# A change to a kernel

A Trainium2 kernel in raw Bass. Each change is traced through the code before it is run; then its result is given, and at the end why.

## The inputs

From the reference program:

~~~python
D_MODEL = 1024
BATCH = 1
SEQ = 128
DEPTH = 2
DEC_BATCH = 1
DEC_SEQ = 512
PAST_LEN = 128
GRID_W = 64
Q_BLOCK = 128
EPS = 1e-6
ROPE_THETA = 10000.0
N_MLA = (DEPTH + 1) // 2
N_GQA = DEPTH // 2
MLA_HEADS = 16
MLA_NOPE = 64
MLA_ROPE = 32
MLA_V = 64
Q_LORA = 384
KV_LORA = 256
KV_DIM = KV_LORA + MLA_ROPE
MLA_SCALE = 1.0 / math.sqrt(MLA_NOPE + MLA_ROPE)
GQA_HEADS = 16
GQA_KV_HEADS = 4
GQA_GROUP = GQA_HEADS // GQA_KV_HEADS
GQA_HEAD_DIM = 64
GQA_SCALE = 1.0 / math.sqrt(GQA_HEAD_DIM)
N_GROUPS = 4
EXPERTS_PER_GROUP = 4
N_EXPERTS = N_GROUPS * EXPERTS_PER_GROUP
TOP_K = 2
EXPERT_FF = 256
kernel_name = "hybrid_mla_gqa_hmoe_diffusion_step"
_drawn_inputs = setup_inputs
def setup_inputs(seed: int = 0) -> dict:
    key = jax.random.key(seed)
    ks = iter(jax.random.split(key, 40))
    f32 = jnp.float32
    D = D_MODEL
    def nrm(shape, scale):
        return scale * jax.random.normal(next(ks), shape, f32)
    def gain(shape):
        return 1.0 + 0.05 * jax.random.normal(next(ks), shape, f32)
    return {
        "x_prompt": nrm((BATCH, SEQ, D), 1.0),
        "x_sample": nrm((DEC_BATCH, DEC_SEQ, D), 1.0),
        "cache_mla": nrm((DEC_BATCH, N_MLA, PAST_LEN, KV_DIM), 1.0),
        "cache_gqa": nrm((DEC_BATCH, N_GQA, PAST_LEN, 2, GQA_KV_HEADS, GQA_HEAD_DIM), 1.0),
        "c": nrm((DEC_BATCH, D), 1.0),
        "c_ctx": nrm((D,), 1.0),
        "ada_w": nrm((DEPTH, D, 6 * D), 0.5 * D ** -0.5),
        "ada_b": nrm((DEPTH, 6 * D), 0.01),
        "norm_mix": gain((DEPTH, D)),
        "norm_ffn": gain((DEPTH, D)),
        "mla_w_dq": nrm((N_MLA, D, Q_LORA), D ** -0.5),
        "mla_q_norm": gain((N_MLA, Q_LORA)),
        "mla_w_uq": nrm((N_MLA, Q_LORA, MLA_HEADS * (MLA_NOPE + MLA_ROPE)), Q_LORA ** -0.5),
        "mla_w_dkv": nrm((N_MLA, D, KV_DIM), D ** -0.5),
        "mla_kv_norm": gain((N_MLA, KV_LORA)),
        "mla_w_uk": nrm((N_MLA, KV_LORA, MLA_HEADS, MLA_NOPE), KV_LORA ** -0.5),
        "mla_w_uv": nrm((N_MLA, KV_LORA, MLA_HEADS, MLA_V), KV_LORA ** -0.5),
        "mla_w_o": nrm((N_MLA, MLA_HEADS * MLA_V, D), (MLA_HEADS * MLA_V) ** -0.5),
        "gqa_w_qkv": nrm((N_GQA, D, (GQA_HEADS + 2 * GQA_KV_HEADS) * GQA_HEAD_DIM), D ** -0.5),
        "gqa_q_norm": gain((N_GQA, GQA_HEAD_DIM)),
        "gqa_k_norm": gain((N_GQA, GQA_HEAD_DIM)),
        "gqa_w_o": nrm((N_GQA, GQA_HEADS * GQA_HEAD_DIM, D), (GQA_HEADS * GQA_HEAD_DIM) ** -0.5),
        "moe_w_group": nrm((DEPTH, D, N_GROUPS), D ** -0.5),
        "moe_b_group": nrm((DEPTH, N_GROUPS), 0.01),
        "moe_w_expert": nrm((DEPTH, D, N_EXPERTS), D ** -0.5),
        "moe_b_expert": nrm((DEPTH, N_EXPERTS), 0.01),
        "moe_w_gate": nrm((DEPTH, N_EXPERTS, D, EXPERT_FF), D ** -0.5),
        "moe_w_up": nrm((DEPTH, N_EXPERTS, D, EXPERT_FF), D ** -0.5),
        "moe_w_down": nrm((DEPTH, N_EXPERTS, EXPERT_FF, D), EXPERT_FF ** -0.5),
        "final_norm": gain((D,)),
    }
def setup_inputs(seed=0):
    import zlib
    import numpy as np
    out = dict(_drawn_inputs(seed))
    spreads = {}
    factors = {'cache_mla': 4.451,
     'cache_gqa': 5.08,
     'ada_b': 3.662,
     'mla_q_norm': 8.0,
     'gqa_q_norm': 8.0,
     'moe_b_group': 5.744,
     'moe_b_expert': 8.0}
    for name, (base, spread) in spreads.items():
        noise = np.random.default_rng([zlib.crc32(name.encode()), seed]).standard_normal(out[name].shape)
        drawn = base * np.exp(spread * noise) if base else spread * noise
        out[name] = __import__('jax').numpy.asarray(drawn.astype(out[name].dtype))
    for name, factor in factors.items():
        out[name] = (out[name] * factor).astype(out[name].dtype)
    return out
~~~

## The kernel

This version passes the check below. Parts that the changes do not touch are left out, as marked.

~~~python
from contextlib import ExitStack
import numpy as np
import concourse.bass as bass
from concourse import mybir
F32 = mybir.dt.float32
I32 = mybir.dt.int32
ALU = mybir.AluOpType
ACT = mybir.ActivationFunctionType
AX = mybir.AxisListType
ds = bass.ds
P = 128
D = 1024
KD = D // P
NTILE = 5
LAT = NTILE - 1
NKEYT = 6
KEYS = NKEYT * P
LKEYS = 5 * P
EPS = 1e-6
HEADS = 16
PAIR = HEADS // 2
NOPE, ROPE, VD = 64, 32, 64
QD = NOPE + ROPE
QL, KVL = 384, 256
KV = KVL + ROPE
KVH, HD = 4, 64
# ... lines 27 to 30 left out
TOK = NTILE * P
PAIRS = 2 * TOK
SLOT_TILES = (PAIRS - NE) // P + NE
# ... lines 34 to 38 left out
BANK = 512
SLOT = 4096
NSLOT = 4
HALF_SLOT = SLOT // 2
PER_PAIR = 2 * NTILE
# ... lines 44 to 51 stand in the diff
ADA_START = 6
ADA_ITEMS = [(0, a, min(AW, 2 * D - a)) for a in range(0, 2 * D, AW)] + [(0, a, min(AW, 6 * D - a)) for a in range(2 * D, 6 * D, AW)]
ADA_0 = len(ADA_ITEMS)
ADA_ITEMS += [(1, a, AW) for a in range(0, 6 * D, AW)]
ADA_ALL = len(ADA_ITEMS)
ADA_OFF = [D * sum(w for _, _, w in ADA_ITEMS[:j]) for j in range(ADA_ALL + 1)]
ADA_PART = {(0, 1): ADA_0, (1, 0): ADA_0 + 6, (1, 1): ADA_ALL}
ADA_FROM = (ADA_START, 8, 10, 12, 15, ADA_0)
ADA_SLOT = (0, 1, 2, 3, 5, 6, 4, 0, 1, 2, 3, 4, 0, 1, 2, 0, 1)
PART_ROWS = ((0, 2 * KD), (2 * KD, 6 * KD))
KCH, QCH = KEYS // 2, TOK // 2
MAKES = ("k", "k", "q", "q", "q", "q")
# ... lines 64 to 70 stand in the diff
ROUNDS = (SLOT_TILES - RING_N - 1) // RING_N
LOOPED = RING_N * ROUNDS
# ... lines 73 to 82 left out
C_TT = C_R4 + NG
# ... lines 84 to 96 left out
STATS = {"mix0": (0, 0), "ffn0": (1, 5), "mix1": (2, 10), "ffn1": (3, 14), "end": (4, 19)}
VB_COND, VB_QN, VB_BIAS, VB_GAIN, VB_END = 0, 16, 19, 35, 43
# ... lines 99 to 102 left out
def split(ap, a):
    return ap.rearrange("p (a b) -> p a b", a=a)
# ... lines 105 to 108 left out
G_KEYS = LKEYS // 2 + P
# ... lines 110 to 118 left out
def program(nc, ctx, A, O):
    def sb(name, cols, dt=F32):
        return ctx.enter_context(nc.sbuf_tensor(name, [P, cols], dt))
# ... lines 122 to 124 left out
    def S(name, layer=None):
        key = name if layer is None else f"{name}_{layer}"
        if key not in sems:
            sems[key] = ctx.enter_context(nc.semaphore(key))
        return sems[key]
# ... lines 130 to 141 left out
    hst, hsum, hinv = sb("hst", HEADS), sb("hsum", HEADS), sb("hinv", HEADS)
# ... lines 143 to 148 left out
    ps = ctx.enter_context(nc.psum_tensor("ps", [P, 8 * BANK], F32))
# ... lines 150 to 153 left out
    def bank(b, n=BANK, at=0):
        return ps[:, b * BANK + at:b * BANK + at + n]
    def ring(at, n):
        return arena[:, at:at + n]
    def ar(at, n):
        return arena[:, RING + at:RING + at + n]
# ... lines 160 to 169 left out
    m_V, m_kT, m_qT = ar(0, NKEYT * D), ar(6144, 4 * KEYS), ar(9216, 4 * TOK)
    m_ckvT, m_qlT = ar(11776, 2 * KEYS), ar(13312, 3 * TOK)
    g_qT, g_V, g_kT = ar(0, HEADS * TOK), ar(10240, NKEYT * NK), ar(15872, KVH * G_KEYS)
    g_turn = ar(13824, 4 * LAT * HD)
    g_qk, g_a, g_b, g_cache = ar(17664, 2 * (NQ + NK)), ar(20224, NQ + NK), ar(21504, NQ + NK), ar(14848, NK)
# ... lines 175 to 193 stand in the diff
    vecb = modg[:, 0:P]
    e_h, e_hT, e_junk, e_r, e_row = ar(0, NTILE * D), ar(6144, 2 * D), ar(8192, D), ar(9216, 1024), ar(11776, 4 * D)
    e_LT = ar(10816, P)
    e_first = [ar(5120 + t * FED * P, FED * P) if t < LAT else ar(10944, FED * P) for t in range(NTILE)]
    gate_m, norm_row = ar(11776, 2 * D), ar(13824, D)
# ... lines 199 to 210 left out
    def step(s):
        m, r = divmod(s, PER_PAIR)
# ... lines 213 to 225 stand in the diff
        return split(W_PT[half][h % 2], NB)[:, :, at * P:(at + 1) * P]
    PV0 = PAIR * NTILE
# ... lines 228 to 230 left out
    def scores(s, keys):
        at = (s % 2) * 2 * BANK
        return split(ps[:, at:at + 2 * BANK], 2)[:, :, 0:keys // 2] if keys > P else split(ps[:, at:at + keys], 1)
    def g_keys_of(j):
        if j == NKEYT - 1:
            return ((0, LKEYS // 2, P, 0),)
        half = LKEYS // 2
        if (j + 1) * P <= half:
            return ((0, j * P, P, 0),)
# ... lines 240 to 245 stand in the diff
        at = m * TOK + it * P
        return oT[l][:, at:at + n * P]
    def ada_bank(j):
        return bank(6 + j % 2 if j < ADA_0 else 7, ADA_ITEMS[j][2])
# ... lines 250 to 258 left out
    def ada_in(l, m):
        return [ADA_0 + 2 * m, ADA_0 + 2 * m + 1] if l == 0 else []
# ... lines 261 to 282 left out
    def slot_of(name):
        kind, s, _ = place[name]
        return (gu_slot if kind == "gu" else dn_slot)[s]
    def landed(name):
        kind, s, _ = place[name]
# ... lines 288 to 309 left out
    def _(sp):
# ... lines 311 to 329 left out
        def experts(l):
# ... lines 331 to 340 left out
            for e in range(NE - RING_N):
                end = end_of(e)
                sp.wait_ge(S("gu_done", l), end)
                load_gu(l, e + RING_N)
                if e:
                    end = end_of(e - 1)
                    sp.wait_ge(S("y_done", l), end)
                    load_dn(l, e + RING_N - 1)
            end = end_of(NE - RING_N - 1)
# ... lines 350 to 381 left out
        for b in range(3):
# ... lines 383 to 385 left out
            if b < 2:
                end = end_of(NE - RING_N + b)
# ... lines 388 to 401 left out
    def _(pool):
# ... lines 403 to 441 left out
    def _(act):
# ... lines 443 to 449 left out
        def square(t, junk):
            act.activation(junk, xt(t), ACT.Square, accum_out=ssq[:, t:t + 1]).then_inc(S("squared"), 1)
            act.drain()
        def root(name, a, b, batch=0):
# ... lines 454 to 456 left out
        def mod_out(j):
# ... lines 458 to 464 left out
            act.activation(raw, ada_bank(j), ACT.Copy).then_inc(S("ada_out"), 1)
            if j >= ADA_START:
                act.wait_ge(S("ada_out"), j + 1)
# ... lines 468 to 490 left out
        def scale(l, t):
            if t == 0:
                act.wait_ge(S("weighted"), l + 1)
# ... lines 494 to 530 stand in the diff
                if r == at:
                    mod_out(j)
            if (m, r) == (0, 3):
                mod_fetch(l, 1)
            if (m, r) == (0, 8):
                mod_store(l)
            if (m, r) == (7, 6):
                act.wait_ge(S("mod_stored"), 32 * (l + 1))
                act.wait_ge(S("made"), len(MAKES) * PAIR)
                for v in range(2):
                    for n, c in ((0, 4), (1, 3)):
                        rows_in(e_row[:, (2 * v + n) * D:(2 * v + n + 1) * D], l, c, v, S("rows_e"))
                act.wait_ge(S("pool_cleared"), 1)
                act.dma_start(split(rw[:], KD)[:, :, NE:NR], A["moe_w_group"][l].rearrange("(k p) n -> p k n", p=P))\
                    .then_inc(S("router_landed"), 16)
                act.dma_start(split(rw[:], KD)[:, :, 0:NE], A["moe_w_expert"][l].rearrange("(k p) n -> p k n", p=P))\
                    .then_inc(S("router_landed"), 16)
        def experts(l):
            def hT_out(t):
# ... lines 550 to 552 left out
                if t == LAT:
                    act.wait_ge(S("half_turned"), l + 1)
                    act.activation(hT[:, 0:BANK], bank(0), ACT.Copy).then_inc(S("half_hT"), 1)
                    act.wait_ge(S("h_turned"), NTILE * l + t + 1)
                    act.activation(hT[:, BANK:D], bank(1), ACT.Copy).then_inc(S("hT_out"), 1)
                else:
                    act.wait_ge(S("h_turned"), NTILE * l + t + 1)
                    act.activation(hT, ps[:, 0:D], ACT.Copy).then_inc(S("hT_out"), 1)
            def parts_out(t):
                act.wait_ge(S("logits_part"), NTILE * l + t + 1)
                act.activation(e_LT, bank(2, P), ACT.Copy).then_inc(S("parts_out"), 1)
            act.wait_ge(S("pv_done"), wide_done(PAIR - 1, HALF[1]) if l else PV0)
# ... lines 565 to 568 left out
            for t in range(NTILE + 2):
# ... lines 570 to 576 left out
                if t == LAT:
                    act.wait_ge(S("half_out"), l + 1)
                    act.activation(e_junk[:, 0:BANK], xt(LAT)[:, 0:BANK], ACT.Square, accum_out=ssq_half[:])
                    act.wait_ge(S("mix_out"), NTILE * (l + 1))
                    act.activation(e_junk[:, BANK:D], xt(LAT)[:, BANK:D], ACT.Square, accum_out=ssq[:, LAT:NTILE]).then_inc(S("squared"), 1)
# ... lines 582 to 585 left out
            act.activation(r_ex, r_sh, ACT.Exp).then_inc(S("r_exp"), 1)
# ... lines 587 to 613 left out
            for x in range(FED):
                act.activation(split(e_xsT[:, nth(x, D)][:, BANK:D], KD // 2), split(ps[:, 6 * BANK:8 * BANK], KD // 2)[:, :, x * P:(x + 1) * P],
                               ACT.Copy).then_inc(S("first_half"), 1)
# ... lines 617 to 649 left out
        def turned_m(t):
            j = t if t > 0 else 5 if t == 0 else 0
            act.wait_ge(S("turned", 0), t + 2)
            if t >= 0:
                for m in range(3):
                    act.activation(m_qlT[:, m * TOK + t * P:m * TOK + (t + 1) * P], bank(4, P, m * P), ACT.Identity,
                                   scale=colb[:, VB_QN + m:VB_QN + m + 1])
# ... lines 657 to 661 left out
        for t in range(NTILE):
# ... lines 663 to 666 left out
            act.activation(m_junk[:, QL:QL + KVL], bank(3, KVL), ACT.Square, accum_out=pst[:, 1:2]).then_inc(S("proj_squared", 0), 1)
# ... lines 668 to 678 left out
        def values_out(j):
            act.wait_ge(S("v_made"), j + 1)
            act.activation(m_V[:, j * D:(j + 1) * D], ps[:, 0:2 * BANK], ACT.Copy).then_inc(S("v_even"), 1)
        for c in range(2):
# ... lines 683 to 689 stand in the diff
            square(t, e_junk)
        scale(0, 0)
        scale(0, 1)
# ... lines 693 to 702 left out
        def turned_g(t):
            j = t if t > 0 else 5 if t == 0 else 0
            act.wait_ge(S("turned", 1), t + 2)
# ... lines 706 to 714 left out
        def squares_g(t, a, b):
            act.wait_ge(S("heads_out"), t + 1 + (t == LAT and a == 0))
            act.activation(qk_work(t, 0, a, b), qk_cols(t, a, b), ACT.Square).then_inc(S("proj_squared", 1), 1)
# ... lines 718 to 723 left out
        for t in range(LAT):
            act.wait_ge(S("projected"), NTILE + t + 1)
            if t >= 2:
                act.wait_ge(S("turned", 1), t)
            heads_out(t, 0, HEADS + KVH).then_inc(S("heads_out"), 1)
            j = t if t > 0 else 5
            act.activation(g_V[:, j * NK:(j + 1) * NK], bank(4, NK, NK), ACT.Copy).then_inc(S("proj_out", 1), 1)
            if t:
                act.wait_ge(S("qk_ready"), t)
# ... lines 733 to 736 left out
            if t == 0:
                act.wait_ge(S("qk_ready"), 1)
                act.dma_start(O[3][0, 0, :, 0].rearrange("t h d -> t (h d)"), g_qk[:, NQ:NQ + NK]).then_inc(S("state_stored"), 16)
                act.wait_ge(S("proj_out", 1), 1)
                act.dma_start(O[3][0, 0, :, 1].rearrange("t h d -> t (h d)"), g_V[:, 5 * NK:6 * NK]).then_inc(S("state_stored"), 16)
# ... lines 742 to 749 left out
        act.activation(g_V[:, LAT * NK:(LAT + 1) * NK], bank(4, NK, NK), ACT.Copy).then_inc(S("proj_out", 1), 1)
# ... lines 751 to 755 left out
        turned_g(LAT)
# ... lines 757 to 763 stand in the diff
            scale(1, t)
        for t in range(NTILE):
            act.wait_ge(S("combined", 1), t + 1)
            b = sum_bank(t)
            act.activation(e_junk, ps[:, b * BANK:(b + 2) * BANK], ACT.Square, accum_out=ssq[:, t:t + 1]).then_inc(S("squared"), 1)
# ... lines 769 to 773 left out
    def _(dve):
        def settle():
            dve.drain()
# ... lines 777 to 804 left out
        def row_stats(name, a, b, batch=0):
            phase, first = STATS[name]
            dve.wait_ge(S("squared"), NTILE * phase + b)
            nc.vector.tensor_scalar(st[:, a:b], ssq[:, a:b], 1.0 / D, EPS, ALU.mult, ALU.add).then_inc(S("mean"), 1)
            dve.wait_ge(S("root"), first + batch + 1)
# ... lines 810 to 828 left out
        def residual(l, it):
            dve.wait_ge(S("mixed"), NTILE * l + it + 1)
            b = mix_bank(it)
            v = 0 if it == 0 else 1
            mix = ps[:, b * BANK:(b + 2) * BANK]
            nc.vector.tensor_tensor(mix, mix, gate_a[:, v * D:(v + 1) * D], ALU.mult)
            settle()
# ... lines 836 to 872 stand in the diff
            nc.vector.tensor_copy(m_kT[0:NOPE, at:at + KCH], bank(7, KCH)[NOPE:P]).then_inc(S("made_out"), 1)
# ... lines 874 to 879 left out
        def hook(l, m, r):
            if l == 0 and m + 1 < PAIR and r in MAKE_AT:
                i = MAKE_AT.index(r)
                if i < 2:
                    key_out(m + 1, i)
                else:
                    query_out(m + 1, i - 2)
            if l == 0 and m and r == 4:
                if m == PAIR - 1:
                    dve.wait_ge(S("table_zeroed"), 16 * ZEROINGS)
# ... lines 890 to 913 stand in the diff
            if t == 0:
# ... lines 915 to 923 left out
            if t >= 2:
                dve.wait_ge(S("turned", 0), t)
# ... lines 926 to 948 left out
        def scale_g(t, n, a, b):
# ... lines 950 to 953 left out
            nc.vector.tensor_scalar(pst[:, 20 + a:20 + b], pst[:, a:b], 1.0 / HD, EPS, ALU.mult, ALU.add).then_inc(S("proj_mean"), 1)
# ... lines 955 to 959 left out
        def times(t, i, a, b):
            at = (2 * i + (a >= HEADS)) * LAT * HD + (t - 1) * HD
            nc.vector.tensor_tensor(split(qk_work(t, i, a, b), b - a), split(qk_cols(t, a, b), b - a),
                                    bmid(g_turn[:, at:at + HD], b - a), ALU.mult)
        def rope_g(t, a, b):
            n = (b - a) * HD // 2
            out = split(qk_cols(t, a, b), n)
            rope(out[..., 0], out[..., 1], split(qk_work(t, 0, a, b), n), split(qk_work(t, 1, a, b), n)).then_inc(S("qk_ready"), 1)
            settle()
        def post_g(t):
# ... lines 970 to 978 left out
            if t == 0:
                q, k = qk_cols(0, 0, HEADS), qk_cols(0, HEADS, ALL_HEADS)
                nc.vector.tensor_tensor(split(q, HEADS), split(q, HEADS), bmid(qkn_row[:, 0:HD], HEADS), ALU.mult)
                nc.vector.tensor_tensor(split(k, KVH), split(k, KVH), bmid(qkn_row[:, HD:2 * HD], KVH), ALU.mult).then_inc(S("qk_ready"), 1)
# ... lines 983 to 1007 left out
        def values_out(j):
            dve.wait_ge(S("v_made"), j + 1)
            nc.vector.tensor_copy(m_V[:, j * D:(j + 1) * D], ps[:, 2 * BANK:4 * BANK]).then_inc(S("v_odd"), 1)
# ... lines 1011 to 1016 left out
        values_out(3)
# ... lines 1018 to 1024 stand in the diff
        T_LG, T_SC, T_M, T_MX, T_O = (R_FREE + k for k in (0, NR, 2 * NR, 2 * NR + G5, 2 * NR + 2 * G5))
# ... lines 1026 to 1074 left out
        def routing(l, first_result):
# ... lines 1076 to 1081 left out
            begin, move, step, more = new(NE), new(NE), new(NE), new(2)
# ... lines 1083 to 1096 left out
            index = const[:, C_TT:C_TT + TT]
# ... lines 1098 to 1134 left out
        def experts(l):
# ... lines 1136 to 1164 left out
            phase, first = STATS[f"ffn{l}"]
# ... lines 1166 to 1195 left out
            for x in range(FED):
                nc.vector.tensor_copy(split(e_xsT[:, nth(x, D)][:, 0:BANK], KD // 2),
                                      split(ps[:, 4 * BANK:6 * BANK], KD // 2)[:, :, x * P:(x + 1) * P]).then_inc(S("xsT_ready", l), 1)
# ... lines 1199 to 1245 left out
        mod_cols(1, 1)
        row_stats("mix1", 2, LAT, 2)
# ... lines 1248 to 1254 stand in the diff
        combine(1, 1)
        for t in range(NTILE):
# ... lines 1257 to 1260 left out
    def _(pe):
        mm = nc.tensor.matmul
        def turn(out, in_, rows=P):
            return nc.tensor.transpose(out, in_, ident[0:rows, 0:rows])
        pe.wait_ge(S("first_inputs"), 16 * len(first_inputs))
        turn(bank(4, VB_END), vecb[0:VB_END], VB_END).then_inc(S("cols_turned"), 1)
        def ada(j):
            c = cond[:].rearrange("p (v k) -> p k v", v=2)
            pe.wait_ge(*ada_landed(j))
            if 2 <= j < ADA_0:
                pe.wait_ge(S("ada_out"), j - 1)
# ... lines 1272 to 1277 left out
        def turn_mods(l):
            pe.wait_ge(S("mod_ready"), 2 * l)
            turn(bank(4 - l, MODC), modt[0:MODC, :], MODC).then_inc(S("mod_turned"), 1)
# ... lines 1281 to 1306 left out
        def mix(l, it, part):
            if it == 0 and part == 0:
                pe.wait_ge(S("wo_landed", l), 64)
                pe.wait_ge(S("oT_latent"), PAIR + l * 2 * PAIR)
                pe.wait_ge(S("oT_prompt"), (l + 1) * PAIR)
                pe.wait_ge(S("pt_ready"), (l + 1) * STEPS)
            if it >= 2 and part == 0:
                pe.wait_ge(S("mix_out"), l * NTILE + it - 1)
            half, ks = part // 2, range(KD // 2 * (part % 2), KD // 2 * (part % 2 + 1))
            w = split((w_wo0, w_wo1)[half], KD)
            for k in ks:
                last = mm(bank(mix_bank(it) + half), oT_block(l, k, it), w[:, k], start=k == 0, stop=k == KD - 1)
            if part == 1 and it == LAT:
# ... lines 1320 to 1340 stand in the diff
                    for odd in range(2):
# ... lines 1342 to 1397 stand in the diff
            l, at, w = ADA_ITEMS[j]
            for a in range(0, w, P):
                k = (at + a) // P
                last = mm(bank(4, MODC)[:, k::2 * KD], mod_raw[j % 2][:, a:a + P], const[:, C_PS:C_PS + 2], start=True, stop=True)
# ... lines 1402 to 1409 left out
        def turn_keys_m(t):
            j = t if t > 0 else 5 if t == 0 else 0
            if t >= 0:
                pe.wait_ge(S("proj_out", 0), t + 1)
                pe.wait_ge(S("turned_out", 0), t + 1)
                for m in range(3):
                    turn(bank(4, P, m * P), m_ql[:, (t % 2) * QL + m * P:(t % 2) * QL + (m + 1) * P])
            key = m_key[:, j * KV:(j + 1) * KV]
# ... lines 1418 to 1426 stand in the diff
                pe.wait_ge(S("qk_ready"), t + 1)
                pe.wait_ge(S("turned_out", 1), t + 1)
                if t < LAT:
                    turn_queries_g(t, 5)
                k = qk_cols(t, HEADS, HEADS + KVH)
# ... lines 1432 to 1436 left out
            last.then_inc(S("turned", 1), 1)
# ... lines 1438 to 1454 left out
        pe.wait_ge(S("ada_out"), ADA_0)
# ... lines 1456 to 1477 left out
        for i in range(len(MAKES)):
            if i == 1:
                pe.wait_ge(S("turned_out", 0), NKEYT)
# ... lines 1481 to 1487 left out
        def score_m(s):
            m, it, h, keys = step(s)
            if s == 0:
                pe.wait_ge(S("v_even"), NKEYT // 2)
                pe.wait_ge(S("v_odd"), NKEYT // 2)
# ... lines 1493 to 1495 left out
            first, w = (5 * P, P) if keys == P else (0, keys // 2)
            at = (h % 4) * TOK + it * P
            for c in range(keys // w):
# ... lines 1499 to 1516 stand in the diff
                if t:
                    pe.wait_ge(S("hT_out"), NTILE * l + t)
# ... lines 1519 to 1536 left out
            def logits(t):
                pe.wait_ge(S("parts_out"), NTILE * l + t + 1)
                mm(bank(2, NR, P), e_LT, const[:, C_SEL:C_SEL + NR], start=True, stop=True).then_inc(S("logits"), 1)
            def rank(t):
# ... lines 1541 to 1546 left out
                if t == NTILE - 1:
                    mm(bank(0, NE), ones, before, start=True, stop=False)
                    mm(bank(0, NE), ones, M, start=False, stop=True).then_inc(S("counted"), 1)
# ... lines 1550 to 1653 left out
            for k in range(1, SLOT_TILES - LOOPED):
                u, more = LOOPED + k, k + 1 < SLOT_TILES - LOOPED
# ... lines 1656 to 1662 left out
                planned_down(R * RING_N + k, u, plan_of, not more)
        experts(0)
        def of_slot(name):
            return slot_of((name, 1, 0)), BANK, (landed((name, 1, 0)), place[(name, 1, 0)][2])
        projection(1, (of_slot("qkv0"), of_slot("qkv1"), of_slot("qkv2")), turn_keys_g, S("proj_out", 1))
# ... lines 1668 to 1675 stand in the diff
                half = slice(HD * c, HD * (c + 1))
                last = mm(scores(s, keys)[:, c], g_qT[half, q:q + P], g_kT[half, at:at + w], start=True, stop=True)
            return last
        def last_sums():
            def part(t, rows, first):
# ... lines 1681 to 1687 left out
            for t in range(NTILE):
                pe.wait_ge(S("gated"), t + 1)
                part(t, e_g[t][:, 0:D], False).then_inc(S("combined", 1), 1)
# ... lines 1691 to 1697 stand in the diff
    c = np.zeros((P, C_END), np.float32)
# ... lines 1699 to 1709 left out
        for f, at in ((np.cos, at_c), (np.sin, at_s)):
# ... lines 1711 to 1740 left out
def kernel(**inputs):
# ... lines 1742 to 1748 left out
    for l in range(2):
        gain = {1: a["norm_mix"][l].reshape(KD, P), 4: a["norm_ffn"][l].reshape(KD, P)}
        for v in range(2):
            for c in range(6):
                bias = a["ada_b"][l].reshape(6, KD, P)[c]
# ... lines 1754 to 1758 left out
    turned = uq[:, :, NOPE:].reshape(QL, HEADS, ROPE // 2, 2)[..., ::-1].reshape(QL, HEADS, ROPE)
# ... lines 1760 to 1778 left out
~~~

## The check

Each version is built for the chip and then run in the instruction-level simulator with its race detector on. The run must end, and the outputs must be finite and agree with the reference within bounds. A version can fail by a data race, a semaphore race, a deadlock, NaN or inf, wrong values, a read of memory that it has not written, or a refusal by the build. The simulator fills memory that was never written with NaN and refuses most reads of bytes that still belong to an earlier tile.

## Change 1, to the kernel above

~~~diff
--- before.py
+++ after.py
@@ -44,8 +44,10 @@
 STEPS = PAIR * PER_PAIR
 NB = LKEYS // P
 QW = 2 * P
-HALF_AT, CTX_AT = (8, 13), 10
-HALF_OUT, CTX_OUT = (13, 18), 11
+GROUPS = PAIR * NTILE
+CTX_AT = 4
+UNITS_AT = ((0, 5, 0, 3), (0, 6, 3, NB), (1, 7, 0, 3), (1, 8, 3, NB))
+LAST_GROUP = GROUPS + 4
 ADA_G = 4
 ADA_Q = P // ADA_G
 AW = 384
@@ -64,7 +66,7 @@
 MAKE_AT = (0, 1, 3, 6, 7, 8)
 ADA_AT = (2, 9)
 PROMPT_AT = 4
-Q_ROPE_AT, Q_TURN_AT, Q_OUT_AT = (0, 1, 2), 5, ((5, 6), (6, 7))
+Q_TURN_AT = (2, NTILE + 1)
 NQ, NK = HEADS * HD, KVH * HD
 SCALE = (QD ** -0.5, HD ** -0.5)
 RING_N = 3
@@ -175,19 +177,22 @@
     g_last, g_last_a, g_last_b = (ar(22784 + k * (NQ + NK), NQ + NK) for k in range(3))
     def qk_cols(t, a, b):
         return g_last[:, a * HD:b * HD] if t == LAT else g_qk[:, (t % 2) * (NQ + NK) + a * HD:(t % 2) * (NQ + NK) + b * HD]
-    def last_query(half, odd):
-        return (split(g_qT[half * HD:(half + 1) * HD], HEADS)[:, odd::2, LAT * P:NTILE * P],
-                split(ps[odd * HD:(odd + 1) * HD, 6 * BANK:8 * BANK], 8))
+    def last_query(batch, half, odd):
+        n = HEADS // 2
+        b = (7, 5)[batch]
+        return (split(g_qT[half * HD:(half + 1) * HD], HEADS)[:, batch * n + odd:(batch + 1) * n:2, LAT * P:NTILE * P],
+                split(ps[odd * HD:(odd + 1) * HD, b * BANK:(b + 1) * BANK], n // 2))
     def qk_work(t, i, a, b):
         if t == LAT and a >= HEADS:
             return ar(26624 + i * NK, NK)[:, (a - HEADS) * HD:(b - HEADS) * HD]
         return ((g_a, g_b), (g_last_a, g_last_b))[t == LAT][i][:, a * HD:b * HD]
     xn = [lambda t, o=o: ar(o + (t % 2) * D, D) for o in (21120, 23040)]
     hT = [lambda t, o=o: ar(o + (2 + t % 2) * D, D) for o in (21120, 23040)]
-    Pb = (ar(17280, 2 * LKEYS), ar(17664, 2 * LKEYS))
+    Pb = ar(17280, 2 * LKEYS)
     PT = ar(18560, 4 * LKEYS)
     W_PT = ((ar(18944, NB * QW), ar(18944 + NB * QW, NB * QW)), (ring(12288, NB * QW), ring(12288 + NB * QW, NB * QW)))
     W_PP = ring(12288 + 2 * NB * QW, 2 * P)
+    G_P = (ar(17664, LKEYS), ar(17664 + LKEYS, LKEYS), ring(15104, LKEYS), ring(15104 + LKEYS, LKEYS))
     oT = (ar(21120, PAIR * TOK), ar(21504, PAIR * TOK))
     mod_raw = (ar(26624, AW), ar(26624 + AW, AW))
     modg, zeros = ar(27392, ADA_G * P), ar(25216, D)
@@ -213,13 +218,14 @@
         it, odd = divmod(r, 2)
         return m, it, 2 * m + odd, P if it == 0 else LKEYS
     def pbuf(l, s, n):
-        return Pb[l][:, (s % 2) * LKEYS:(s % 2) * LKEYS + n]
+        return G_P[s % 4][:, 0:n] if l else Pb[:, (s % 2) * LKEYS:(s % 2) * LKEYS + n]
+    def turned_at(s):
+        keys = step(s)[3]
+        return 4 * BANK if s % 2 == 0 else 6 * BANK if keys == P else 6 * BANK - P
     def ptbuf(s, n):
         return PT[:, (s % 4) * LKEYS:(s % 4) * LKEYS + n]
-    def pt_out(l, s):
+    def pt_out_g(s):
         m, it, h, keys = step(s)
-        if l == 0:
-            return ptbuf(s, keys)
         if it == 0:
             return W_PP[:, (h % 2) * P:(h % 2 + 1) * P]
         half, at = divmod(it - 1, 2)
@@ -240,6 +246,8 @@
         if j * P >= half:
             return ((1, j * P - half, P, 0),)
         return ((0, j * P, half - j * P, 0), (1, 0, (j + 1) * P - half, half - j * P))
+    def half_bank(half):
+        return bank(7, QW, half * QW)
     def oT_out(it):
         return bank(7, P) if it == 0 else bank(6, P, (it - 1) * P)
     def oT_block(l, m, it, n=1):
@@ -494,37 +502,46 @@
             act.wait_ge(gathered(t, 0), gathers(l, t) if t else 16 * (l + 1))
             a = e_g[t][:, 0:D]
             act.activation(a, a, ACT.Copy, scale=w_pair[:, t:t + 1]).then_inc(S("scaled"), 1)
-        def heads(l, hook):
-            g = l * STEPS
+        def exp(l, s):
+            keys, b = step(s)[3], s % HEADS
+            act.wait_ge(S("max_ready"), l * STEPS + s + 1)
+            act.activation(split(pbuf(l, s, keys), 2 if keys > P else 1), scores(s, keys), ACT.Exp, bias=hst[:, b:b + 1],
+                           accum_out=hsum[:, b:b + 1]).then_inc(S("exp_ready"), 1)
+        def heads(hook):
             for s in range(STEPS + 2):
                 if s >= 2:
                     j = s - 2
                     keys = step(j)[3]
-                    act.wait_ge(S("p_turned"), g + j + 1)
-                    m, it = step(j)[0:2]
-                    if l == 0 and j >= 4:
+                    act.wait_ge(S("p_turned"), j + 1)
+                    if j >= 4:
                         act.wait_ge(S("pv_done"), (j - 4) // 2 + 1)
-                    if l and m:
+                    act.activation(ptbuf(j, keys), ps[:, 4 * BANK:4 * BANK + keys], ACT.Copy).then_inc(S("pt_ready"), 1)
+                if s < STEPS:
+                    exp(0, s)
+                    hook(0, *divmod(s, PER_PAIR))
+        def heads_g(hook):
+            for p in range(GROUPS + 1):
+                for s in (2 * p, 2 * p + 1) if p < GROUPS else ():
+                    exp(1, s)
+                    hook(1, *divmod(s, PER_PAIR))
+                for j in (2 * p - 2, 2 * p - 1) if p else ():
+                    m, it, _, keys = step(j)
+                    act.wait_ge(S("p_turned"), STEPS + j + 1)
+                    if m:
                         act.wait_ge(S("pv_done"), wide_done(m - 1, HALF[(it - 1) // 2] if it else CTX))
-                    turned = ps[:, 4 * BANK:4 * BANK + keys]
-                    act.activation(pt_out(l, j), split(turned, NB) if l and it else turned, ACT.Copy).then_inc(S("pt_ready"), 1)
-                if s < STEPS:
-                    keys = step(s)[3]
-                    act.wait_ge(S("max_ready"), g + s + 1)
-                    b = s % HEADS
-                    act.activation(split(pbuf(l, s, keys), 2 if keys > P else 1), scores(s, keys), ACT.Exp, bias=hst[:, b:b + 1],
-                                   accum_out=hsum[:, b:b + 1]).then_inc(S("exp_ready"), 1)
-                    hook(l, *divmod(s, PER_PAIR))
+                    turned = ps[:, turned_at(j):turned_at(j) + keys]
+                    act.activation(pt_out_g(j), split(turned, NB) if it else turned, ACT.Copy).then_inc(S("pt_ready"), 1)
+                if p in Q_TURN_AT:
+                    batch = Q_TURN_AT.index(p)
+                    act.wait_ge(S("turned", 1), NKEYT + 1 + batch)
+                    for half in range(2):
+                        out, in_ = last_query(batch, half, 0)
+                        act.activation(out, in_, ACT.Copy, scale=SCALE[1]).then_inc(S("last_queries"), 1)
         def key_out(m, c):
             act.wait_ge(S("made"), len(MAKES) * m + c + 1)
             at = (2 * m % 4) * KEYS + c * KCH
             act.activation(m_kT[0:NOPE, at:at + KCH], bank(7, KCH)[0:NOPE], ACT.Copy).then_inc(S("made_even"), 1)
         def hook(l, m, r):
-            if l and m == 0 and r in Q_OUT_AT[0]:
-                i = Q_OUT_AT[0].index(r)
-                act.wait_ge(S("turned", 1), NKEYT + 1)
-                out, in_ = last_query(i, 0)
-                act.activation(out, in_, ACT.Copy, scale=SCALE[1]).then_inc(S("last_queries"), 1)
             if l == 0 and m + 1 < PAIR and r < 2:
                 key_out(m + 1, r)
             for j, at in zip(ada_in(l, m), ADA_AT):
@@ -683,7 +700,7 @@
             key_out(0, c)
             values_out(2 * c)
         values_out(4)
-        heads(0, hook)
+        heads(hook)
         experts(0)
         def square_g(t):
             act.wait_ge(S("combined", 0), t + 1)
@@ -757,7 +774,7 @@
         root_g(NTILE + 1, 0, HEADS)
         act.activation(ssq_half[:], tri[:, 0:1], ACT.Exp)
         act.wait_ge(S("turned_out", 1), NKEYT)
-        heads(1, hook)
+        heads_g(hook)
         experts(1)
         act.dma_start(norm_row, A["final_norm"].unsqueeze(0).broadcast_to([P, D])).then_inc(S("final_landed"), 16)
         for t in range(3):
@@ -836,37 +853,56 @@
             nc.vector.tensor_tensor(xt(it), xt(it), mix, ALU.add).then_inc(S("mix_out"), 1)
         def prompt_out(l, m):
             dve.wait_ge(S("pv_done"), wide_done(m, CTX) if l else m * NTILE + 1)
-            nc.vector.tensor_copy(oT_block(l, m, 0), oT_out(0)).then_inc(S("oT_prompt"), 1)
+            nc.vector.tensor_copy(oT_block(l, m, 0), bank(7, P)).then_inc(S("oT_prompt"), 1)
         def latent_out(m):
             dve.wait_ge(S("pv_done"), m * NTILE + NTILE)
             nc.vector.tensor_copy(oT_block(0, m, 1, LAT), bank(6)).then_inc(S("oT_latent"), 1)
         def half_out(m, half):
             dve.wait_ge(S("pv_done"), wide_done(m, HALF[half]))
-            nc.vector.tensor_copy(oT_block(1, m, 1 + 2 * half, 2), bank(6 + half, QW)).then_inc(S("oT_latent"), 1)
-        def heads(l, hook):
-            g = l * STEPS
+            nc.vector.tensor_copy(oT_block(1, m, 1 + 2 * half, 2), half_bank(half)).then_inc(S("oT_latent"), 1)
+        def peak(l, s):
+            b = s % HEADS
+            dve.wait_ge(S("scored"), l * STEPS + s + 1)
+            nc.vector.tensor_reduce(hst[:, b:b + 1], scores(s, step(s)[3]), AX.XY, ALU.max, negate=True)\
+                .then_inc(S("max_ready"), 1)
+        def normalize(l, j):
+            b, keys = j % HEADS, step(j)[3]
+            dve.wait_ge(S("exp_ready"), l * STEPS + j + 1)
+            nc.vector.reciprocal(hinv[:, b:b + 1], hsum[:, b:b + 1])
+            settle()
+            nc.vector.tensor_scalar(pbuf(l, j, keys), pbuf(l, j, keys), hinv[:, b:b + 1], None, ALU.mult)\
+                .then_inc(S("p_ready"), 1)
+        def heads(hook):
             for s in range(STEPS + 1):
                 if s < STEPS:
-                    b = s % HEADS
-                    dve.wait_ge(S("scored"), g + s + 1)
-                    nc.vector.tensor_reduce(hst[:, b:b + 1], scores(s, step(s)[3]), AX.XY, ALU.max, negate=True)\
-                        .then_inc(S("max_ready"), 1)
+                    peak(0, s)
                 if s >= 1:
-                    j = s - 1
-                    b, keys = j % HEADS, step(j)[3]
-                    dve.wait_ge(S("exp_ready"), g + j + 1)
-                    nc.vector.reciprocal(hinv[:, b:b + 1], hsum[:, b:b + 1])
-                    settle()
-                    nc.vector.tensor_scalar(pbuf(l, j, keys), pbuf(l, j, keys), hinv[:, b:b + 1], None, ALU.mult)\
-                        .then_inc(S("p_ready"), 1)
+                    normalize(0, s - 1)
                 if s < STEPS:
-                    hook(l, *divmod(s, PER_PAIR))
-            if l == 0:
-                latent_out(PAIR - 1)
-            else:
-                prompt_out(1, PAIR - 1)
-                half_out(PAIR - 1, 0)
-                half_out(PAIR - 1, 1)
+                    hook(0, *divmod(s, PER_PAIR))
+            latent_out(PAIR - 1)
+        def heads_g(hook):
+            for p in range(LAST_GROUP):
+                if p < GROUPS:
+                    for s in (2 * p, 2 * p + 1):
+                        peak(1, s)
+                if p - 1 in Q_TURN_AT:
+                    batch = Q_TURN_AT.index(p - 1)
+                    dve.wait_ge(S("turned", 1), NKEYT + 1 + batch)
+                    for half in range(2):
+                        out, in_ = last_query(batch, half, 1)
+                        nc.vector.tensor_scalar(out, in_, SCALE[1], None, ALU.mult).then_inc(S("last_queries"), 1)
+                m, r = divmod(p - CTX_AT, NTILE)
+                if 0 <= m < PAIR and r == 0:
+                    prompt_out(1, m)
+                for half, at, _, end in UNITS_AT:
+                    m, r = divmod(p - at, NTILE)
+                    if 0 <= m < PAIR and r == 0 and end == NB:
+                        half_out(m, half)
+                if p < GROUPS:
+                    for s in (2 * p, 2 * p + 1):
+                        normalize(1, s)
+                        hook(1, *divmod(s, PER_PAIR))
         def key_out(m, c):
             dve.wait_ge(S("made"), len(MAKES) * m + c + 1)
             at = ((2 * m + 1) % 4) * KEYS + c * KCH
@@ -890,24 +926,11 @@
                 latent_out(m - 1)
             if l == 0 and r == PROMPT_AT + 1:
                 prompt_out(l, m)
-            if l and m:
-                if r == CTX_OUT - PER_PAIR:
-                    prompt_out(l, m - 1)
-                for half in range(2):
-                    if r == HALF_OUT[half] - PER_PAIR:
-                        half_out(m - 1, half)
-            if l and m == 0 and r in Q_ROPE_AT:
-                i = Q_ROPE_AT.index(r)
-                if i < 2:
-                    times(LAT, i, 0, HEADS)
-                else:
-                    settle()
-                    rope_g(LAT, 0, HEADS)
-            if l and m == 0 and r in Q_OUT_AT[1]:
-                i = Q_OUT_AT[1].index(r)
-                dve.wait_ge(S("turned", 1), NKEYT + 1)
-                out, in_ = last_query(i, 1)
-                nc.vector.tensor_scalar(out, in_, SCALE[1], None, ALU.mult).then_inc(S("last_queries"), 1)
+            if l and m == 0 and r < 2:
+                times(LAT, r, 0, HEADS)
+            if l and m == 0 and r == 2:
+                settle()
+                rope_g(LAT, 0, HEADS)
             if (m, r) == (0, 7):
                 modulation(l, 1)
         def post_m(t):
@@ -1018,7 +1041,7 @@
         query_out(0, 2)
         query_out(0, 3)
         values_out(5)
-        heads(0, hook)
+        heads(hook)
         def rt(at, cols):
             return e_r[:, at:at + cols]
         G5 = NG + 1
@@ -1248,7 +1271,7 @@
         norm(1, 2)
         combine(0, 4)
         projection(1, post_g)
-        heads(1, hook)
+        heads_g(hook)
         experts(1)
         dve.wait_ge(S("final_landed"), 16)
         combine(1, 0)
@@ -1320,21 +1343,20 @@
                 last.then_inc(S("half_mixed"), 1)
             if part == 3:
                 last.then_inc(S("mixed"), 1)
-        def spare_free(l, m, r):
-            more = l == 0 and m + 1 < PAIR
+        def spare_free(m, r):
+            more = m + 1 < PAIR
             pe.wait_ge(S("made_out"), len(MAKES) * (m + 1) + sum(at < r for at in MAKE_AT) if more else len(MAKES) * PAIR)
             pe.wait_ge(S("made_even"), 2 * (m + 1) + sum(at < r for at in MAKE_AT[0:2]) if more else 2 * PAIR)
-            pe.wait_ge(S("ada_out"), ADA_0 + 2 * m + sum(at < r for at in ADA_AT) if l == 0 else ADA_ALL)
-            if l * PAIR + m + (r > PROMPT_AT):
-                pe.wait_ge(S("oT_prompt"), l * PAIR + m + (r > PROMPT_AT))
-        def heads(l, score, v_of, hook):
-            g = l * STEPS
+            pe.wait_ge(S("ada_out"), ADA_0 + 2 * m + sum(at < r for at in ADA_AT))
+            if m + (r > PROMPT_AT):
+                pe.wait_ge(S("oT_prompt"), m + (r > PROMPT_AT))
+        def heads(score, v_of, hook):
             def pair(p):
                 m, it = divmod(p, NTILE)
                 blocks, first = (1, 5) if it == 0 else (LKEYS // P, 0)
                 pe.wait_ge(S("pt_ready"), 2 * p + 2)
                 if it == 0:
-                    spare_free(0, m, PROMPT_AT)
+                    spare_free(m, PROMPT_AT)
                 if m and it == 1:
                     pe.wait_ge(S("oT_latent"), m)
                 for j in range(blocks):
@@ -1342,56 +1364,84 @@
                         last = mm(oT_out(it)[VD * odd:VD * (odd + 1)], v_of(2 * m + odd, first + j),
                                   ptbuf(2 * p + odd, blocks * P)[:, j * P:(j + 1) * P], start=j == 0, stop=j == blocks - 1)
                 last.then_inc(S("pv_done"), 1)
+            for s in range(STEPS + 4):
+                if s < STEPS:
+                    if s >= 2:
+                        pe.wait_ge(S("exp_ready"), s - 1)
+                    score(s).then_inc(S("scored"), 1)
+                if 0 <= s - 2 < STEPS:
+                    j = s - 2
+                    keys = step(j)[3]
+                    pe.wait_ge(S("p_ready"), j + 1)
+                    if j:
+                        pe.wait_ge(S("pt_ready"), j)
+                    for k in range(keys // P):
+                        last = turn(ps[:, 4 * BANK + k * P:4 * BANK + (k + 1) * P], pbuf(0, j, keys)[:, k * P:(k + 1) * P])
+                    last.then_inc(S("p_turned"), 1)
+                if s < STEPS:
+                    hook(*divmod(s, PER_PAIR))
+                if s >= 4 and s % 2 == 0:
+                    pair((s - 4) // 2)
+        def heads_g(score, v_of, last_turns):
+            g = STEPS
             def context(m):
                 pe.wait_ge(S("pt_ready"), g + m * PER_PAIR + 2)
                 if m:
                     pe.wait_ge(S("oT_latent"), PAIR + 2 * m)
                 else:
-                    pe.wait_ge(S("oT_prompt"), PAIR)
+                    pe.wait_ge(S("last_queries"), 4)
                 for odd in range(2):
                     last = mm(bank(7, P)[VD * odd:VD * (odd + 1)], v_of(2 * m + odd, NKEYT - 1), W_PP[:, odd * P:(odd + 1) * P],
                               start=True, stop=True)
                 last.then_inc(S("pv_done"), 1)
-            def unit(m, half, j):
-                if j == 0:
+            def units(m, half, first, end):
+                if first == 0:
                     pe.wait_ge(S("pt_ready"), g + m * PER_PAIR + 6 + 4 * half)
                     if half:
+                        pe.wait_ge(S("oT_latent"), PAIR + 2 * m + 1)
+                    else:
                         pe.wait_ge(S("oT_prompt"), PAIR + m + 1)
-                    elif m:
-                        pe.wait_ge(S("oT_latent"), PAIR + 2 * m - 1)
-                for odd in range(2):
-                    last = mm(bank(6 + half, QW)[VD * odd:VD * (odd + 1)], v_of(2 * m + odd, j),
-                              W_PT[half][odd][:, j * QW:(j + 1) * QW], start=j == 0, stop=j == NB - 1)
-                if j == NB - 1:
+                for j in range(first, end):
+                    for odd in range(2):
+                        last = mm(half_bank(half)[VD * odd:VD * (odd + 1)], v_of(2 * m + odd, j),
+                                  W_PT[half][odd][:, j * QW:(j + 1) * QW], start=j == 0, stop=j == NB - 1)
+                if end == NB:
                     last.then_inc(S("pv_done"), 1)
-            def wide(s):
-                for half in range(2):
-                    m, j = divmod(s - HALF_AT[half], PER_PAIR)
-                    if 0 <= m < PAIR and j < NB:
-                        unit(m, half, j)
-                m, r = divmod(s - CTX_AT, PER_PAIR)
+            def turns(j):
+                m, it, _, keys = step(j)
+                if it == 0:
+                    for s in (j, j + 1):
+                        pe.wait_ge(S("p_ready"), g + s + 1)
+                        turn(ps[:, turned_at(s):turned_at(s) + P], pbuf(1, s, P)).then_inc(S("p_turned"), 1)
+                    return
+                a, b = pbuf(1, j, keys), pbuf(1, j + 1, keys)
+                pe.wait_ge(S("p_ready"), g + j + 1)
+                for k in range(NB):
+                    last = turn(ps[:, turned_at(j) + k * P:turned_at(j) + (k + 1) * P], a[:, k * P:(k + 1) * P])
+                pe.wait_ge(S("p_ready"), g + j + 2)
+                first = turn(ps[:, turned_at(j + 1):turned_at(j + 1) + P], b[:, 0:P])
+                first.then_inc(S("p_turned"), 1)
+                for k in range(1, NB):
+                    last = turn(ps[:, turned_at(j + 1) + k * P:turned_at(j + 1) + (k + 1) * P], b[:, k * P:(k + 1) * P])
+                last.then_inc(S("p_turned"), 1)
+            for p in range(LAST_GROUP):
+                if p < GROUPS:
+                    for s in (2 * p, 2 * p + 1):
+                        if p:
+                            pe.wait_ge(S("exp_ready"), g + s - 1)
+                        score(s).then_inc(S("scored"), 1)
+                m, r = divmod(p - CTX_AT, NTILE)
                 if 0 <= m < PAIR and r == 0:
                     context(m)
-            for s in range(STEPS + 8 if l else STEPS + 4):
-                if s < STEPS:
-                    if s >= 2:
-                        pe.wait_ge(S("exp_ready"), g + s - 1)
-                    score(s).then_inc(S("scored"), 1)
-                if 0 <= s - 2 < STEPS:
-                    j = s - 2
-                    keys = step(j)[3]
-                    pe.wait_ge(S("p_ready"), g + j + 1)
-                    if j:
-                        pe.wait_ge(S("pt_ready"), g + j)
-                    for k in range(keys // P):
-                        last = turn(ps[:, 4 * BANK + k * P:4 * BANK + (k + 1) * P], pbuf(l, j, keys)[:, k * P:(k + 1) * P])
-                    last.then_inc(S("p_turned"), 1)
-                if s < STEPS:
-                    hook(l, *divmod(s, PER_PAIR))
-                if l:
-                    wide(s)
-                elif s >= 4 and s % 2 == 0:
-                    pair((s - 4) // 2)
+                for half, at, first, end in UNITS_AT:
+                    m, r = divmod(p - at, NTILE)
+                    if 0 <= m < PAIR and r == 0:
+                        units(m, half, first, end)
+                if 0 < p <= GROUPS:
+                    pe.wait_ge(S("pt_ready"), g + 2 * p - 2)
+                    turns(2 * p - 2)
+                if p in Q_TURN_AT:
+                    last_turns(Q_TURN_AT.index(p))
         pe.wait_ge(S("cond_ready"), 1)
         def sum_parts(j):
             pe.wait_ge(S("ada_out"), j + 1)
@@ -1418,9 +1468,9 @@
             for m in range(2):
                 turn(bank(5, P, m * P), key[:, m * P:(m + 1) * P])
             turn(ps[0:ROPE, 5 * BANK + 2 * P:5 * BANK + 3 * P], key[:, KVL:KV]).then_inc(S("turned", 0), 1)
-        def turn_queries_g(t, at):
-            for m in range(8):
-                last = turn(ps[:, at * BANK + m * P:at * BANK + (m + 1) * P], qk_cols(t, 2 * m, 2 * m + 2))
+        def turn_queries_g(t, at, first=0, end=HEADS // 2):
+            for m in range(first, end):
+                last = turn(ps[:, at * BANK + (m - first) * P:at * BANK + (m - first + 1) * P], qk_cols(t, 2 * m, 2 * m + 2))
             return last
         def turn_keys_g(t):
             if t >= 0:
@@ -1499,18 +1549,15 @@
                 k = (h % 4) * KEYS + first + c * w
                 last = mm(scores(s, keys)[:, c], m_qT[:, at:at + P], m_kT[:, k:k + w], start=True, stop=True)
             return last
-        def hook(l, m, r):
-            if l and m == 0 and r == Q_TURN_AT:
-                pe.wait_ge(S("qk_ready"), NTILE + 1)
-                turn_queries_g(LAT, 6).then_inc(S("turned", 1), 1)
-            if l == 0 and m + 1 < PAIR and r in MAKE_AT:
-                spare_free(l, m, r)
+        def hook(m, r):
+            if m + 1 < PAIR and r in MAKE_AT:
+                spare_free(m, r)
                 make(m + 1, MAKE_AT.index(r))
-            for j, at in zip(ada_in(l, m), ADA_AT):
+            for j, at in zip(ada_in(0, m), ADA_AT):
                 if r == at:
-                    spare_free(l, m, r)
+                    spare_free(m, r)
                     ada(j)
-        heads(0, score_m, lambda h, j: m_V[:, j * D + h * VD:j * D + (h + 1) * VD], hook)
+        heads(score_m, lambda h, j: m_V[:, j * D + h * VD:j * D + (h + 1) * VD], hook)
         def experts(l):
             def turn_h(t):
                 pe.wait_ge(*(S("half_h"), l + 1) if t == LAT else (S("h_ready"), NTILE * l + t + 1))
@@ -1668,8 +1715,8 @@
         pe.wait_ge(S("turned_out", 1), NKEYT)
         def score_g(s):
             m, it, h, keys = step(s)
-            if m == 0 and it == LAT:
-                pe.wait_ge(S("last_queries"), 4)
+            if it == LAT and h in (0, HEADS // 2):
+                pe.wait_ge(S("last_queries"), 4 if h == 0 else 8)
             first, w = (LKEYS // 2, P) if keys == P else (0, keys // 2)
             at, q = (h // 4) * G_KEYS + first, h * TOK + it * P
             for c in range(keys // w):
@@ -1691,7 +1738,12 @@
                 if t == 1:
                     pe.wait_ge(S("y_ready"), 1)
                     part(LAT, xt(LAT), True)
-        heads(1, score_g, lambda h, j: g_V[:, j * NK + (h // 4) * HD:j * NK + (h // 4 + 1) * HD], hook)
+        def last_turns(batch):
+            pe.wait_ge(S("qk_ready"), NTILE + 1)
+            if batch:
+                pe.wait_ge(S("pt_ready"), STEPS + PER_PAIR)
+            turn_queries_g(LAT, (7, 5)[batch], 4 * batch, 4 * batch + 4).then_inc(S("turned", 1), 1)
+        heads_g(score_g, lambda h, j: g_V[:, j * NK + (h // 4) * HD:j * NK + (h // 4 + 1) * HD], last_turns)
         experts(1)
         last_sums()
 def constants():
~~~

### Trace

1. The diff, in order.
 - Constants: `GROUPS` = 40, `CTX_AT` = 4, `UNITS_AT`, `LAST_GROUP` = 44, `Q_TURN_AT` = (2, 6).
 - `last_query(batch, half, odd)`: PSUM bank 7 for batch 0, bank 5 for batch 1, four blocks each.
 - `Pb` becomes one buffer. `G_P` has four 640-column slots, two in the arena and two in the ring. `turned_at` places layer 1 transposes in banks 4 to 6. `half_bank` is bank 7 in two halves.
 - ACT: `exp`, `heads`, `heads_g`; the query copies leave the hook.
 - DVE: `peak`, `normalize`, `heads_g`; the rope stays in the hook at r 0 to 2, and the query copies move.
 - PE: `spare_free` for layer 0 only; `heads` split; `heads_g` with `context`, `units`, `turns`; `last_turns`; the `score_g` wait on `last_queries`.

2. Space. `G_P` is ar 17664..18304 and 18304..18944, then ring 15104..15744 and 15744..16384. `W_PP` ends at 12288 + 2560 + 256 = 15104. With the visible `NSLOT` = 4 and `SLOT` = 4096, the ring's fourth slot ends at 16384. `W_PT[0]` begins at ar 18944 and `g_kT` ends at 15872 + 1792 = 17664. The slots abut without overlap. The loads that later refill this ring slot sit in left-out lines.

3. Is a `G_P` slot overwritten while PE still reads it? `exp(1, s)` with s = 2p writes slot s % 4, last used by s − 4. PE turns s − 4 = 2p − 4 in group p − 1, ahead of `score(2p)`. The exp waits for `max_ready`, which waits for that score's `scored`, and the Trainium skill's TensorE page has matmuls start and complete in program order. For s = 4 (p = 2), `turns(0)` ran in group 1. Closed.

4. Score banks. `score(s)` for p > 0 waits `exp_ready` at g + s − 1, so exp s − 2, the previous reader of banks chosen by s % 2, is done; its peak came before that exp. At s = 2 the value is g + 1, meaning exp 0. Closed.

5. Transposes share bank 5. For 640 keys the even step covers bank 4 and bank 5 columns 0..127; the odd step starts at 6·512 − 128, taking bank 5 columns 384..511 and all of bank 6. Does ACT read the even half of bank 5 while PE writes the odd half? `first.then_inc(S("p_turned"), 1)` signals the even step only once the odd step's bank 5 block is also written, and blocks k = 1..4 lie in bank 6. The next `turns` waits `pt_ready` at g + 2p − 2, so both copies are finished. The ordinary copies are safe.

6. Bank 7. `context(0)` at p = 4 waits `last_queries` ≥ 4. Batch 0 gives ACT two increments (group 2) and DVE two (p = 3). Batch 1 cannot add early: its `turned` increment comes from PE group 6, after that context. `units(0, 0, 0, 3)` at p = 5 waits `oT_prompt` PAIR + 1; half 1 at p = 7 waits `oT_latent` PAIR + 1, given by `half_out(0, 0)` in DVE group 6. `context(1)` at p = 9 waits PAIR + 2, from DVE group 8. The order context, half 0, half 1 in `pv_done` stays the old one. No conflict in bank 7.

7. Any cycle of waits? PE group p needs exps 2p − 2 and 2p − 1 (ACT group p − 1), normalizations 2p − 2 and 2p − 1 (DVE group p − 1), and copies through 2p − 3 (ACT group p − 1). ACT group p needs peaks from DVE group p and turns from PE group p. DVE at p = 3 waits `turned` NKEYT + 1 from the end of PE group 2, which needs `qk_ready` NTILE + 1 from DVE group 1 (s = 2). At the end, p = 40..43 run the remaining units, with (1, 8) at 35 + 8 = 43 and `LAST_GROUP` = 44. No cycle.

8. `g_last` is ar 22784..24064 and overlaps `oT[1]` from m = 2 on. `prompt_out(1, 2)` waits for a `pv_done` of PE group 14, after `last_turns(1)` in group 6. Closed by PE order.

9. Bank 5 and batch 1, on entry. `last_turns(1)` at p = 6 waits `pt_ready` STEPS + 10, so copies through j = 9 are done. `turns(10)`, just before it, has m = 1, it = 0, and uses only bank 4 and bank 6. Then `turn_queries_g(LAT, 5, 4, 8)` fills bank 5 columns 0..511 and raises `turned` to NKEYT + 2. Entry is clean.

10. Does anything hold PE's next write to bank 5 until those queries have been read out? The readers: ACT in group 6 runs exp 12 and 13, copies j = 10 and 11 (each raising `pt_ready`), and only then reads bank 5 at `last_query(1, half, 0)`. DVE reads at p = 7 (`p - 1 in Q_TURN_AT`), after peaks 14 and 15 and before `normalize(1, 14)`.

11. PE group 7, wait by wait.
 - `score(14)`: `exp_ready` g + 13, exp 12. `score(15)`: g + 14, exp 13. ACT does both exps before its bank 5 reads.
 - `score_g`'s `last_queries` wait: s = 14 and 15 have it = 2, so it does not apply; value 8 is asked for only at h = 8, it = LAT, s = 48.
 - Context: 7 − 4 = 3, r = 3, none. Units: only (1, 7, 0, 3), waiting `pt_ready` g + 10 and `oT_latent` PAIR + 1, the latter from DVE group 6.
 - `pt_ready` g + 12: copies through j = 11, again before ACT's bank 5 reads.
 - `turns(12)`: m = 1, it = 1, 640 keys. It waits `p_ready` g + 13 for the even step and g + 14 for the odd, both normalized in DVE group 6.
 
 No wait names `last_queries`, and none depends on DVE's group 7 reads.

12. The writes then reached: even block k = 4 lands at 4·512 + 512 = bank 5 column 0, and odd block 0 at bank 5 column 384, across all partitions. ACT reads partitions 0..63 of bank 5 and DVE partitions 64..127, all 512 columns, twice each. These are the same bytes, with no semaphore path from either reader to the writer. Could peaks 14 and 15 delay PE? They need `scored` from PE, while PE goes straight on to the units and `turns(12)` without needing `max_ready`. Step 5's `pt_ready` protection therefore covers the ordinary copies but not this use of the bank. The PSUM page of the Trainium skill also says two engines on one bank and quadrant at once raise a collision.

13. Forecast. The missing order exists in the dependency graph on every schedule, so a race detector should flag it in group 7 of layer 1. Were it to slip by, overwritten queries for heads 8, 9, 14 and 15 would give wrong values, which ranks behind. The remaining new accesses close. A data race on PSUM bank 5, between PE's `turns(12)` and the `last_query` batch 1 reads, is expected.

Verdict before the run: it fails with a data race (chance of passing: 5 in 100).

### Result

The version failed with a data race.

~~~text
PsumBankConflict: PSUM bank conflict (core 0): PE WRITE(ps) and the earlier Activation READ(ps) both use PSUM bank 5, partitions 0-31, and nothing orders them: the earlier instruction is Activation instruction #581 and engine PE is only synchronized with Activation instructions through #579.
Prior Instruction I-2577 : ACT Activation out=[dt.float32@arena_set+2856448:[[44288, 64], [1280, 4], [1, 128]]] in=[dt.float32@ps_set+2560:[[4096, 64], [1, 512]], 0, 0.125, 0] func=ActivationFunctionType.Copy  update:S[last_queries]++1
Current Instruction I-9558 :  PE Matmult out=[dt.float32@ps_set+2560:[[4096, 128], [1, 128]]] in=[dt.float32@const_set:[[2208, 128], [1, 128]], dt.float32@arena_set+34560:[[44288, 128], [1, 128]]] start_tensor_calc=True stop_tensor_calc=True is_transpose=True tile_size=(128, 128) tile_position=(0, 0) 
~~~

## Trying a fix

Steps 10 to 12 found it: the Matmult is block 4 of `turns(12)`, since arena offset 34560 is `G_P[0]` column 512. Activation #581 is the batch 1, half 1 read of bank 5, while PE is synchronized only through #579. `turns(12)` needs `last_queries` at 8.

~~~diff
--- before.py
+++ after.py
@@ -1440,4 +1440,6 @@
                 if 0 < p <= GROUPS:
                     pe.wait_ge(S("pt_ready"), g + 2 * p - 2)
+                    if p == Q_TURN_AT[1] + 1:
+                        pe.wait_ge(S("last_queries"), 8)
                     turns(2 * p - 2)
                 if p in Q_TURN_AT:
~~~

The total of 8 counts all four ACT and all four DVE copies, so PE cannot write bank 5 before any of them ends. No cycle follows: the DVE copies need peaks 14 and 15, whose scores PE issues earlier in group 7, and ACT needs only group 6 work. Bank 7 already waits for 4. The remaining risk is a second fault, above all in the left-out loads that refill the ring columns now used by `G_P`. Chance of passing: 85 in 100.

The patched version passed the check.

The run confirms that the eight `last_queries` increments order PE after both engines' bank 5 reads; the patched version was not run on a chip. The patch cures the fault and keeps the change. It gives up the overlap of those reads with `turns(12)`, blocks 0 to 3 in bank 4 included. The later wait for 8 in `score_g` is now redundant.

## Why change 1 failed

The rule comes from the message: two engines on the same PSUM bank and partitions need an order between them. Before the change, the queries sat in banks 6 and 7, and the `score_g` wait for `last_queries` 4 came at s = 8, before `wide(8)` first wrote there. The Trainium skill's PSUM page says such a collision raises an error and returns wrong data, and a late read would find overwritten queries. A run on a chip could go wrong in the same way (not run).

The trace in hindsight. Steps 9 to 12 decided it, and they hold. The message names one of the two reading engines, ACT; the DVE read of step 12 is not in it, and the wait for 8 covers that one too.

Step 2's "The slots abut without overlap" holds for the ranges that it names, but it leaves out `g_qk`, ar 17664 to 20224, which contains the first two slots, 17664 to 18944, as it contained the old `Pb[1]`. That did not affect the finding.

Step 2 also leaves the ring's refills to left-out lines, and step 6's `pv_done` order rests on the unprinted `wide_done`. The patched version's pass leaves no fault reported there in the simulator.

To carry over. When a scratch PSUM bank is lent to a second use inside a pipelined loop, check that the next ordinary writer of that bank is ordered, directly or through other waits, after the borrowed data's readers, since the usual copy-out semaphore may be raised before they run.
